# A change to a kernel

A Trainium2 kernel in raw Bass. Each change is traced through the code before it is run; then its result is given, and at the end why.

## The inputs

From the reference program:

~~~python
D_MODEL = 1024
BATCH = 1
SEQ = 256
DEPTH = 2
PLE_DIM = 256
R_HEADS = 4
R_DK = 64
R_DV = 128
R_CHUNK = 128
ROPE_BASE = 10000.0
M_HEADS = 4
M_DK = 64
M_DV = 128
M_CHUNK = 64
M_CONV = 4
AB_MIX = R_HEADS * R_DV + M_HEADS * M_DV
AB_SIZES = (R_HEADS * R_DK, R_HEADS * R_DK, R_HEADS * R_DV, R_HEADS * R_DV,
            M_HEADS * M_DK, M_HEADS * M_DK, M_HEADS * M_DV, M_HEADS * M_DV,
            M_HEADS, M_HEADS)
AB_COLS = sum(AB_SIZES)
N_HEADS = 16
N_KV_GROUPS = 2
HEAD_DIM = 64
CMP_BLOCK = 32
CMP_STRIDE = 16
CMP_HIDDEN = 256
SLC_BLOCK = 64
N_SELECT = 16
WINDOW = 512
Q_BLOCK = 128
NSA_SIZES = (N_HEADS * HEAD_DIM,) + (N_KV_GROUPS * HEAD_DIM,) * 6 + (N_HEADS * 3,)
NSA_COLS = sum(NSA_SIZES)
D_FF = 2816
FFN_CONV = 3
NEG = -1e30
BIG = 1e30
EPS = 1e-6
GRID_W = 64
CTX_LEN = 256
N_EVEN = (DEPTH + 1) // 2
N_ODD = DEPTH // 2
FOURIER_GROUPS = 4
FOURIER_GROUP_DIM = 128
FOURIER_WIDTH = FOURIER_GROUPS * FOURIER_GROUP_DIM
CONV_GROUPS = 4
CONV_WIDTH = 512
def setup_inputs(seed=0):
    out = dict(first_inputs(seed))
    for name, value in second_inputs(seed + 1).items():
        if name != "x":
            out[name + "_2"] = value
    return out
def setup_inputs(seed=0):
    import zlib
    import numpy as np
    out = dict(_drawn_inputs(seed))
    spreads = {}
    factors = {'ab_conv_b': 4.736,
     'ab_ret_norm_g': 5.344,
     'ab_ig_b': 8.0,
     'ab_m_norm_g': 5.768,
     'nsa_norm_g': 7.436,
     'nsa_q_norm_g': 8.0,
     'nsa_k_norm_g': 8.0,
     'nsa_cmp_pos_k': 8.0,
     'nsa_gate_b': 6.603,
     'ffn_norm_g': 2.882,
     'ffn_conv_b': 4.158,
     'ple_norm_g': 4.304,
     'ple_gate_norm_g': 8.0,
     'ctx_2': 13.323,
     'b_mod_2': 5.339,
     'norm_mix_g_2': 7.407,
     'norm_ffn_g_2': 36.559,
     'q_norm_g_2': 64.0,
     'k_norm_g_2': 64.0,
     'sink_logit_2': 8.0,
     'b_router_g_2': 57.612,
     'b_router_e_2': 64.0,
     'nsa_cmp_pos_v': 5.985,
     'c_ctx_2': 2.701}
    for name, (base, spread) in spreads.items():
        noise = np.random.default_rng([zlib.crc32(name.encode()), seed]).standard_normal(out[name].shape)
        drawn = base * np.exp(spread * noise) if base else spread * noise
        out[name] = __import__('jax').numpy.asarray(drawn.astype(out[name].dtype))
    for name, factor in factors.items():
        out[name] = (out[name] * factor).astype(out[name].dtype)
    return out
~~~

## The kernel

This version passes the check below. Parts that the changes do not touch are left out, as marked.

~~~python
from contextlib import ExitStack
import numpy as np
import concourse.bass as bass
from concourse import mybir
F32 = mybir.dt.float32
I32 = mybir.dt.int32
U32 = mybir.dt.uint32
ALU = mybir.AluOpType
ACT = mybir.ActivationFunctionType
AXX = mybir.AxisListType.X
P = 128
D = 1024
T = 256
KC = D // P
# ... lines 15 to 18 left out
NC_CMP = (T - 32) // 16 + 1
NE = 32
FE = 512
CAP = 64
# ... lines 23 to 28 stand in the diff
        a = np.asarray(a, np.float64)
        full = np.zeros((P, a.shape[1]))
        full[:a.shape[0]] = a
        entries.append((name, full))
# ... lines 33 to 73 left out
    add("iota", np.broadcast_to(np.arange(P), (P, P)))
# ... lines 75 to 77 left out
    add("token", i[:, None] + P * np.arange(4)[None, :] - NO_TOKEN)
    late = ("ident", "eps", "ones", "up_to", "iota", "number_in_slot", "token", "axcos0", "axsin0", "band0", "axcos1", "axsin1", "band1")
# ... lines 80 to 98 left out
def param_table(x):
# ... lines 100 to 114 left out
    items += [(f"b_mod{i}{v}", pk(x["b_mod_2"][i, D * v:D * v + D])) for i in range(2) for v in range(6)]
# ... lines 116 to 131 left out
    def step(self, instr, *keys):
        instr.then_inc(self.sem, 1)
        self.n += 1
        for k in keys:
            assert (self.name, k) not in self.table or self.table[self.name, k] == self.n, k
            self.table[self.name, k] = self.n
        return instr
    def settle(self):
        self.eng.wait_ge(self.sem, self.n)
def build_program(nc, a, out, table, PARAM_AT, stop=None):
    ctx = ExitStack()
    with ctx:
# ... lines 144 to 147 left out
        X = sb("resid", 4 * D)[:, :].rearrange("p (t d) -> p t d", t=4)
        HTF = sb("normed_t", KC * 512)[:, :]
        HT = HTF.rearrange("p (k t) -> p k t", k=KC)
        XS = sb("scaled", 2 * D)[:, :].rearrange("p (t d) -> p t d", t=2)
        ring = sb("ring", RING * 4096)
        CST = sb("consts", CONST_AT["decay0"][0] + 7760)
        Z = sb("arena", 12288)
        GB = sb("rows_bcast", 2 * D)[:, :].rearrange("p (t d) -> p t d", t=2)
# ... lines 156 to 159 left out
        PS = ctx.enter_context(nc.psum_tensor("psum", [P, 8, 512], F32))
        slots = [ring[:, i * 4096:(i + 1) * 4096] for i in range(RING)]
        sems = {n: sem(f"{n}_done") for n in ("pe", "act", "dve", "pool")}
# ... lines 163 to 168 left out
        def cst(name, rows=P):
            o, n = CONST_AT[name]
            return CST[0:rows, o:o + n]
        ident = cst("ident")
        def upto(who, key):
            return table.get((who, key), 1)
# ... lines 175 to 187 left out
        on = lambda st: stop is None or order.index(st) <= order.index(stop)
# ... lines 189 to 205 left out
        def mod_tile(i, m_):
            w = a["w_mod_2"][i].rearrange("(p k) n -> p k n", k=KC)
            wtile(f"mod{i}.{m_}", (lambda s: s.rearrange("p (k n) -> p k n", k=4),
                                   w[:, 4 * (m_ % 2):4 * (m_ % 2) + 4, D * (m_ // 2):D * (m_ // 2) + D]))
        def ffn_tiles(i):
# ... lines 211 to 220 left out
            for d in range(6):
                nk = min(4, FC - 4 * d)
                wtile(f"ffn{i}.down{d}",
                      (lambda s, nk=nk: s[:, 0:nk * D].rearrange("p (c n) -> p c n", n=D),
# ... lines 225 to 278 left out
            for i in range(2):
                if moe_at[i] == n + 1:
                    before_moe[i] = list(last)
        def W(name):
# ... lines 283 to 288 stand in the diff
        rows_written = [sem(f"mod_rows{i}_written") for i in range(2)]
        modc_loaded = [sem(f"mod_columns{i}_loaded") for i in range(2)]
        gates_written = [sem(f"gate_rows{i}_written") for i in range(2)]
        gate_loaded = [sem(f"gate{j}_loaded") for j in range(4)]
# ... lines 293 to 337 left out
        def norm_table(ac, p):
            p.step(ac.activation(SM[0:1, 824:825], cst("eps", 1), ACT.Sqrt))
        def norm_act_tile(ac, p, name, t):
            p.step(ac.activation(XS[:, t % 2, :], X[:, t, :], ACT.Square, accum_out=SM[:, 800 + t:801 + t]))
            p.settle()
            p.step(ac.activation(SM[:, 804 + t:805 + t], SM[:, 800 + t:801 + t], ACT.Sqrt, bias=cst("eps"), scale=1.0 / D), f"{name}.rs{t}")
# ... lines 344 to 351 left out
        def norm_scale(dv, p, name, t):
# ... lines 353 to 355 left out
            p.step(dv.tensor_scalar(XS[:, t % 2, :], X[:, t, :], SM[:, 808 + t:809 + t], None, ALU.mult), f"{name}.xs{t}")
        def norm_dve(dv, p, name, tiles, g, shift=None, scaled=()):
# ... lines 358 to 362 left out
        def norm_columns(dv, p, name, tiles, g, shift=None):
            for t in tiles:
                for hf in range(1 if (name, t) in SHARED else 2):
                    dv.wait_ge(sems["pe"], upto("pe", f"{name}.tr{t}{hf}"))
                    if shift is not None:
# ... lines 368 to 373 left out
                        continue
# ... lines 375 to 410 left out
        def ab_pe(te):
# ... lines 412 to 474 left out
            def ml_scores(h):
# ... lines 476 to 479 left out
                p.step(pe.matmul(PS[:, 1, 0:256], cst(f"head{h}", 4), G4, start=True, stop=True), f"ml.gb{h}")
# ... lines 481 to 534 left out
        def ab_act(ac, p):
# ... lines 536 to 557 left out
            p.step(ac.activation(gates4[:, 256:512], gates4[:, 256:512], ACT.Ln, bias=cst("ones", 4)[:, 0:1]), "ab.ln")
# ... lines 559 to 603 left out
        def head_norm_sums(dv, p, tag):
            for t in range(2):
                dv.wait_ge(sems["act"], upto("act", f"{tag}.sq{t}"))
                p.step(dv.tensor_reduce(SR2[:, t, 0:4], h4(RTMP[:, 2 * t:2 * t + 2, :].rearrange("p a b -> p (a b)")), AXX, ALU.add))
# ... lines 608 to 617 left out
        def ab_dve(dv, p):
            norm_dve(dv, p, "n.ab", (0, 1), lambda t: g_ab)
            dv.wait_ge(consts_loaded, 16)
            for t in range(2):
# ... lines 622 to 624 left out
                cs = cst(f"cos{t}").unsqueeze(1).to_broadcast([P, 8, 32])
                sn = cst(f"sin{t}").unsqueeze(1).to_broadcast([P, 8, 32])
# ... lines 627 to 652 left out
            p.step(dv.tensor_tensor_scan(LN, cst("ones", 4), lf, 0.0, ALU.mult, ALU.add))
# ... lines 654 to 659 left out
            def ret_decay(h):
                dv.wait_ge(sems["pe"], upto("pe", f"ret.s{h}"))
                p.step(dv.tensor_tensor(PB[:, h, :], PS[:, h % 2, 0:384], cst(f"decay{h}"), ALU.mult), f"ret.p{h}")
# ... lines 663 to 678 left out
            def ml_causal(h):
# ... lines 680 to 682 left out
                p.step(dv.tensor_tensor(PB[:, h, :], PS[:, 0, 0:384], cst("causal_mul"), ALU.mult), f"ml.ps{h}")
# ... lines 684 to 732 left out
            for t in range(2):
                for n in range(2):
# ... lines 735 to 737 left out
                    xr = X[:, t, 512 * n:512 * n + 512]
# ... lines 739 to 762 left out
        def mod_sum(te, i, v):
            te.eng.wait_ge(sems["dve"], upto("dve", f"mod{i}.{2 * v + 1}.used"))
            te.take(3, "dve", f"mod{i}.row{v}")
            for r in range(2):
                for h in range(2):
                    g = 32 * (2 * r + h)
                    m = te.eng.matmul(PS[g:g + 32, 3, :], cst("ones")[:, 0:32], MACC[:, v % 2, r, 512 * h:512 * h + 512], start=True, stop=True)
# ... lines 770 to 775 left out
        def mod_row_act(ac, i, v):
            ac.wait_ge(sems["dve"], upto("dve", f"mod{i}.row{v}"))
            for r in range(2):
                ac.dma_start(mod_dram[i, r, D * v:D * v + D].rearrange("(h n) -> h n", h=2), MROW[64 * r:64 * r + 64:32, :])\
                    .then_inc(rows_written[i], 16)
        def mod_columns_pool(po, i):
            po.wait_ge(rows_written[i], 32 * 6)
            for r in range(2):
                po.dma_start(MODC[:, i, r], mod_dram[i, r].rearrange("(v p k) -> p v k", v=6, p=P)).then_inc(modc_loaded[i], 16)
            po.wait_ge(sems["dve"], upto("dve", f"mod{i}.col"))
            for v in (2, 5):
                for r in range(2):
                    po.dma_start(mod_dram[i, r, D * v:D * v + D].rearrange("(p k) -> p k", p=P), MODC[:, i, r, v, :])\
# ... lines 789 to 803 left out
        DOWN_V = GB[:, 0, 0:512]
# ... lines 805 to 821 left out
        def ffn_pe(te, i):
# ... lines 823 to 834 left out
            def taken(which, reader):
                te.take(DOWN_BANK[which], *reader)
            def down(d):
                te.weights(f"ffn{i}.down{d}")
                for j in (2 * d, 2 * d + 1):
                    first = j % 2 == 0
                    pe.wait_ge(sems["dve"], upto("dve", f"ffn{i}.g{2 * j + 1}"))
                    if j == 0:
                        taken(1, ("act", f"ffn{i}.v"))
                        taken(2, ("dve", f"ffn{i}.x11"))
# ... lines 845 to 849 left out
                    if j == 0:
                        taken(7, ("dve", f"ffn{i}.x21"))
                        taken(5, ("dve", f"ffn{i}.x22"))
# ... lines 853 to 856 left out
                    if j == 0:
                        taken(6, ("dve", f"ffn{i}.u2"))
                        taken(4, ("dve", f"ffn{i}.res11"))
                    product(6, (j,))
                    product(4, (j,))
                    if j == 0:
                        taken(3, ("dve", f"ffn{i}.res10"))
# ... lines 864 to 1135 left out
        NST = Z[:, 11862:12102]
# ... lines 1137 to 1401 left out
        def nsa_dve(dv, p):
# ... lines 1403 to 1509 left out
            st = [NST[:, 100 + 32 * t:116 + 32 * t] for t in range(2)]
# ... lines 1511 to 1552 left out
            for w in range(n + 2):
                for u in range(2):
                    if w < n:
# ... lines 1556 to 1560 left out
                        for a_ in range(2):
                            o, q = L * a_, 16 * (w // 4) + 8 * a_ + 2 * (w % 4) + u
                            p.step(dv.tensor_tensor_reduce(NB[w % 3][:, u, o:o + L], PS[:, 2 * (w % 2) + u, o:o + L],
                                                           cst("causal_add")[:, P * (1 - t):256], -1.0, 3e38, ALU.add, ALU.min, NMX[:, q:q + 1]),
# ... lines 1565 to 1594 left out
            for t in range(2):
                for n in range(2):
# ... lines 1597 to 1599 left out
                    xr = X[:, t, 512 * n:512 * n + 512]
# ... lines 1601 to 1614 left out
        ET2 = {"a": quarter(Z[:, 5120:6144]), "c": quarter(GB[:, 0, :]), "h": quarter(Z[:, 8192:9216]), "b": quarter(GB[:, 0, :])}
        ET3 = {"a": quarter(Z[:, 6144:7168]), "c": quarter(GB[:, 1, :]), "h": quarter(Z[:, 9216:10240]), "b": quarter(GB[:, 1, :])}
# ... lines 1617 to 1633 left out
        def em_pe(te):
# ... lines 1635 to 1698 left out
            for n in range(9):
                if n < 8:
                    s_, g = n // 4, n % 4
                    te.take(4 + n % 2, "act", f"em.fx{n}")
                    for t2 in range(2):
                        m = pe.matmul(PS[:, 4 + n % 2, 0:256], EA[:, 2 * s_ + t2, P * g:P * g + P], cst(f"dft{t2}"), start=t2 == 0, stop=t2 == 1)
                    p.step(m, f"em.f{n}")
                if n >= 1:
# ... lines 1707 to 1711 left out
                    pe.matmul(PS[:, 6 + v % 2, 0:256], cst("dft_cos"), EFX[:, v % 2, 0:256], start=True, stop=False)
                    p.step(pe.matmul(PS[:, 6 + v % 2, 0:256], cst("dft_nsin"), EFX[:, v % 2, 256:512], start=False, stop=True), f"em.g{v}")
# ... lines 1714 to 1771 left out
        def residual(dv, p, tag, who, src, t, n, gate, key, buf):
            xr = X[:, t, 512 * n:512 * n + 512]
# ... lines 1774 to 1776 left out
        def em_dve(dv, p):
# ... lines 1778 to 1892 left out
            def plain(q):
                dv.wait_ge(sems["pe"], upto("pe", f"em.o2{q}"))
                residual(dv, p, "em", "pe", PS[:, OUT_BANK[1][q], :], q, 0, GB[:, 0, :], f"em.res0{q}", RES[:, q, :])
# ... lines 1896 to 1899 left out
            def block_out(which, q, part, t, n, key):
                summed(which, q, part, RES[:, q, :], key)
                p.settle()
                residual(dv, p, "em", "pe", RES[:, q, :], t, n, GB[:, t // 2, :], f"em.res{n}{t}", RES[:, q, :])
# ... lines 1904 to 2062 left out
        def at_dve(dv, p):
# ... lines 2064 to 2068 left out
            def head_norm(key, src, ng, o, g, free):
                dv.wait_ge(sems["act"], upto("act", key + ".sq"))
                s = WST[:, o:o + ng]
                p.step(dv.tensor_reduce(s, WSQ[:, 0:64 * ng].rearrange("p (h e) -> p h e", h=ng), AXX, ALU.add))
# ... lines 2073 to 2083 left out
            def rotate(t, ng, dsts, key):
                x = WN[:, 0:64 * ng].rearrange("p (h a s e) -> p h a s e", h=ng, a=2, s=2)
                b = lambda c: cst(c).rearrange("p (a e) -> p a e", a=2).unsqueeze(1).to_broadcast([P, ng, 2, 16])
# ... lines 2087 to 2121 left out
            for w in range(n + 2):
                for u in range(2):
                    if w < n:
# ... lines 2125 to 2129 left out
                        p.step(dv.tensor_tensor_reduce(WB[w % 3][:, u, :], PS[:, 2 * (w % 2) + u, :], cst(f"band{t}"), -1.0, WNS[:, h:h + 1],
# ... lines 2131 to 2159 left out
            for t in range(2):
                for n in range(2):
# ... lines 2162 to 2164 left out
                    residual(dv, p, "at", "pe", PS[:, 4 + 2 * t + n, :], t, n, GB[:, 0, :], f"at.res{n}{t}", RES[:, t % 2, :])
# ... lines 2166 to 2172 left out
        DEAD = CST[:, CONST_AT["decay0"][0]:][:, 0:7760]
        ROUTER = PRM[:, 0:288].rearrange("p (k n) -> p k n", k=8)
        TOKEN_IN = DEAD[:, 7680:7744].rearrange("p (c t) -> p c t", c=PAIRS)
        SLOT_GATE = DEAD[:, 7744:7760]
# ... lines 2177 to 2183 left out
        class Experts:
            def __init__(self, layer, nt, following):
                self.l, self.nt, self.following = layer, nt, following
                self.lanes = 2 if nt == 4 else 4
                self.cap, self.groups = P // self.lanes, NE // self.lanes
                self.tiles = 3 * NE
                self.over_row = cst("iota") if nt == 4 else DEAD[:, 3456:3456 + CAP]
# ... lines 2191 to 2194 left out
                self.xm_written = s("inputs_written")
# ... lines 2196 to 2199 left out
                self.free = "yx" if nt == 2 else "yc"
                self.unit_bank = [(5, 0, 1)[i % 3] for i in range(2 * nt)]
                self.selected = s("over_selection_steps")
                self.picked, self.xa = s("over_rows_picked"), s("over_rows_copied")
                self.t1, self.m1, self.t2, self.m2 = s("over_rows_turned"), s("over_hidden_ready"), s("over_hidden_turned"), s("over_block_ready")
                self.xt, self.sl, self.y = s("over_rows_t_copied"), s("over_silu_done"), s("over_block_copied")
                self.h, self.g = s("over_hidden_copied"), s("over_gated_done")
# ... lines 2207 to 2212 stand in the diff
                own = [slots[slot_of[n]] for n in self.owners]
                mid, top = Z[:, 4096:8192], Z[:, 8192:12288]
                rest = DEAD[:, 2944:3584]
                if nt == 4:
                    self.homes = ["free", "own0", "own1", "own2", "own4", "own3", "top", "mid", "normed"]
                    self.slots = [DEAD[:, 3584:7680], own[0], own[1], own[2], own[4], own[3], top, mid, HTF]
                    self.YW = [DEAD[:, 0:1024], DEAD[:, 1024:2048]]
                    self.turned, self.hidden_t, self.pick_at = DEAD[:, 2048:3072], XSF[:, 0:512], DEAD[:, 3072:3584]
                else:
                    at_tables = CST[:, CONST_AT["axcos0"][0]:][:, 0:4096]
                    self.homes = ["free", "own0", "own1", "own2", "mid", "top", "tables", "own3", "own4", "parts", "normed"]
                    parts = [X[:, 2:4, :].rearrange("p t d -> p (t d)"), GB[:, 1, :], Z[:, 2048:3072]]
                    self.slots = [DEAD[:, 3584:7680], own[0], own[1], own[2], mid, top, at_tables, own[3], own[4], parts, HTF]
                    self.YW = [XSF[:, 0:1024], XSF[:, 272:400]]
# ... lines 2227 to 2233 left out
                self.PICK = self.pick_at.rearrange("p (t n) -> p t n", t=nt)
# ... lines 2235 to 2245 left out
                self.OHW = self.YW[1][:, 0:64 * nt].rearrange("p (t k e) -> p t k e", t=nt, k=2)
                self.FIRST = R[:, 560:560 + self.lanes * nt].rearrange("p (t h) -> p t h", t=nt)
                self.SEL = XSF[:, 1280:1280 + P * nt].rearrange("p (t h r) -> p t h r", t=nt, h=self.lanes)
                self.TM = SM[:, 256:256 + 64 * nt].rearrange("p (t k e) -> p t k e", t=nt, k=2)
# ... lines 2250 to 2252 left out
                self.HR = (self.YW[0] if nt == 4 else rest)[:, 0:2 * self.cap * nt].rearrange("p (t k r) -> p t k r", t=nt, k=2)
# ... lines 2254 to 2258 left out
                self.rk, self.qq, self.st, self.sl_, self.ov = [q(i, 2 * nt).rearrange("p (t k) -> p t k", t=nt) for i in range(7, 12)]
# ... lines 2260 to 2279 left out
            def load_weights(self, sp, n):
# ... lines 2281 to 2284 left out
                elif home == "free":
                    if self.l:
                        sp.wait_ge(sems["pe"], upto("pe", moe[0].done_with(moe[0].last_in(0))))
                elif home in ("tables", "parts"):
                    sp.wait_ge(sems["dve"], upto("dve", "at.y3"))
                elif home == "normed":
                    sp.wait_ge(sems["pe"], upto("pe", f"{self.L}.xmt{self.nt - 1}1"))
                elif home == "mid":
                    sp.wait_ge(sems["dve"], upto("dve", "em.res03" if self.nt == 4 else "at.y3"))
                elif home == "top" and self.nt == 4:
                    sp.wait_ge(sems["pe"], upto("pe", "em.out0.used"))
                elif home == "top":
# ... lines 2297 to 2323 left out
            def sp(self, sp, tiles):
# ... lines 2325 to 2333 left out
                with sp.If(n > 0):
                    sp.dma_start(self.OXM[:, 0:self.nt, :], xm_dram[0:P * self.nt, :].rearrange("(t p) d -> p t d", p=P)).then_inc(self.o_rows, 16)
                    with sp.Fori(0, n) as j:
                        sp.wait_ge(self.y, j + 1)
                        e = sp.value_load(OVF[0:1, bass.ds(j, 1)], min_val=0, max_val=NE - 1)
                        for k in range(3):
                            src = self.w[k][bass.ds(e, 1)].rearrange("a (p k) n -> p (a k n)", p=P)
# ... lines 2341 to 2345 left out
                    load_tile(sp, name, parts)
            def pe_turn(self, te, c):
                pe, p, L, b = te.eng, te.p, self.L, c % 2
                pe.wait_ge(self.rows_in[b], 16 * (c // 2) + 16 * b)
# ... lines 2350 to 2356 stand in the diff
                for hf in range(2):
                    for j in range(4):
                        m = pe.transpose(PS[:, hf, P * j:P * j + P], XG[:, b, 512 * hf + P * j:512 * hf + P * j + P], ident)
                    p.step(m, f"{L}.turn{hf}.{c}")
# ... lines 2361 to 2369 left out
            def pe_hidden(self, te, c, q):
# ... lines 2371 to 2376 left out
                for k in range(KC):
                    if (q, k) == (0, 4):
                        pe.wait_ge(sems["dve"], upto("dve", f"{L}.xt1.{c}"))
                    for h in range(self.lanes):
                        r = slice(self.cap * h, self.cap * h + self.cap)
# ... lines 2382 to 2385 left out
            def pe_out(self, te, c):
                pe, p, L = te.eng, te.p, self.L
                last = c == self.groups - 1
                ending = last and self.nt == 2
                if ending:
                    pe.matmul(PS[:, 6, 0:384], ident, CST[:, 0:384], start=True, stop=True)
                pe.wait_ge(sems["dve"], upto("dve", f"{L}.prod.{c}"))
# ... lines 2393 to 2399 stand in the diff
                self.loaded(pe, c, 2)
                pe.wait_ge(sems["act"], upto("act", f"{L}.hgt.{c}"))
                def product(n, rows_):
                    if c >= 1 and 0 in rows_:
                        pe.wait_ge(sems["dve"], upto("dve", f"{L}.{self.free}{n}.{c - 1}"))
                    for j in rows_:
                        for h in range(self.lanes):
                            r = slice(self.cap * h, self.cap * h + self.cap)
                            m = pe.matmul(PS[r, 6 + n, :], self.HGT[:, j, r], self.weights(c, 2, h, D * j + 512 * n, 512),
# ... lines 2409 to 2411 left out
                if ending:
# ... lines 2413 to 2419 left out
                elif last:
# ... lines 2421 to 2428 left out
            def pe_combine(self, te, c, part):
                pe, p, L = te.eng, te.p, self.L
                pe.wait_ge(sems["dve"], upto("dve", f"{L}.pick.{c}"))
                for i in part:
                    t, n = self.units[i]
                    pe.wait_ge(sems["dve"], upto("dve", f"{L}.{('yx', 'yc')[t // 2]}{n}.{c}"))
                    if i >= 3:
                        pe.wait_ge(sems["dve"], upto("dve", f"{L}.add{i - 3}.{c}"))
                    elif i == 1 and self.nt == 2:
                        pe.wait_ge(sems["act"], upto("act", f"{L}.xt0.{min(c + 1, self.groups - 1)}"))
                    elif i and c + 2 < self.groups:
                        wait(pe, *(("act", f"{L}.xt0.{c + 2}") if i == 1 else ("dve", f"{L}.xt1.{c + 2}")))
                    m = pe.matmul(PS[:, self.unit_bank[i], :], self.PICK[:, t, :], self.YW[t // 2][:, 512 * n:512 * n + 512], start=True, stop=True)
                    p.step(m, f"{L}.sum{i}.{c}")
            def pe_slot_gates(self, te):
# ... lines 2444 to 2446 left out
                for t, k in choices:
                    for h in range(self.lanes):
                        m = pe.matmul(PS[self.cap * h:self.cap * h + self.cap, 5, 0:self.groups], self.HR[:, t, k, :], self.OHW[:, t, k, h::self.lanes],
                                      start=(t, k) == choices[0], stop=(t, k) == choices[-1])
                p.step(m, f"{L}.gates")
            def pe(self, te):
# ... lines 2453 to 2501 left out
                ones, blocks = cst("ones")[:, 0:P], PS[:, b, 0:32 * (nt + 1)].rearrange("p (t e) -> p t e", e=NE)
                pe.matmul(blocks, cst("up_to"), self.CT, start=True, stop=False)
# ... lines 2504 to 2515 left out
                for t, k in choices:
                    for h in range(self.lanes):
                        m = pe.matmul(PS[self.cap * h:self.cap * h + self.cap, 5, 0:self.groups], self.HR[:, t, k, :], self.OHT[:, t, k, h::self.lanes],
                                      start=(t, k) == choices[0], stop=(t, k) == choices[-1])
                p.step(m, f"{L}.lists")
                for c in range(self.groups):
# ... lines 2522 to 2526 left out
                            pe.matmul(PS[:, 6, :], ident, CST[:, 0:512], start=True, stop=True)
                    self.pe_hidden(te, c, 1)
                    late = self.nt == 2 and c == 0
                    if c + 1 < self.groups and not late:
# ... lines 2531 to 2537 stand in the diff
                        n = pe.value_load(OVF[0:1, 16:17], min_val=0, max_val=15)
                    self.pe_out(te, c)
                    if late:
                        self.pe_turn(te, 1)
# ... lines 2542 to 2596 left out
            def act(self, ac, p, after):
# ... lines 2598 to 2633 left out
                ac.activation(SM[0:1, 831:832], cst("ones", 1)[:, 0:1], ACT.Copy).then_inc(self.y, 1)
# ... lines 2635 to 2649 left out
                p.step(ac.activation(SM[0:1, 830:831], cst("ones", 1)[:, 0:1], ACT.Copy), f"{L}.stored")
# ... lines 2651 to 2663 left out
            def dve(self, dv, p):
                L, nt, l, cap, last = self.L, self.nt, self.l, self.cap, self.groups - 1
                def do(instr, *key):
                    p.step(instr, *key)
                    p.settle()
# ... lines 2669 to 2680 left out
                iota = cst("iota")[:, 0:NE]
                bc = lambda v, n: v.unsqueeze(2).to_broadcast([P, v.shape[1], n])
                gl, el = self.LG[:, :, 0:4], self.LG[:, :, 4:36]
                i4 = iota[:, 0:4].unsqueeze(1).to_broadcast([P, nt, 4])
                do(dv.tensor_reduce(self.gm, gl, AXX, ALU.max))
                do(dv.tensor_tensor(self.GO, gl, bc(self.gm, 4), ALU.is_equal))
                do(dv.scalar_tensor_tensor(out=self.GO, in0=self.GO, scalar=-64.0, in1=i4, op0=ALU.mult, op1=ALU.add))
                do(dv.tensor_reduce(self.tmp, self.GO, AXX, ALU.min))
                do(dv.tensor_tensor(self.GO, self.GO, bc(self.tmp, 4), ALU.not_equal))
# ... lines 2690 to 2697 left out
                for t in range(nt):
                    p.step(dv.max_index(EIDX[:, 8 * t:8 * t + 8], self.M8[:, t], el[:, t]))
                p.settle()
                do(dv.tensor_copy(self.IF, EIDX[:, 0:8 * nt].rearrange("p (t n) -> p t n", t=nt)))
                do(dv.tensor_tensor(self.OH, self.IF[:, :, 0:2].unsqueeze(3).to_broadcast([P, nt, 2, NE]),
                                    iota.unsqueeze(1).unsqueeze(1).to_broadcast([P, nt, 2, NE]), ALU.is_equal))
                do(dv.tensor_tensor(self.CT[:, 0:nt, :], self.OH[:, :, 0, :], self.OH[:, :, 1, :], ALU.add), f"{L}.ct")
# ... lines 2705 to 2709 left out
                def in_slots(hot, numbers):
                    n = numbers.shape[2]
                    if nt == 4:
                        return dv.tensor_tensor(hot, numbers.unsqueeze(3).to_broadcast([P, nt, n, cap]),
                                                cst("number_in_slot").unsqueeze(1).unsqueeze(1).to_broadcast([P, nt, n, cap]), ALU.is_equal)
                    every = [P, nt * n, 8, 4]
                    number_in_slot = cst("iota")[:, 1:33].rearrange("p (b a) -> p a b", b=4)
                    return dv.tensor_tensor(hot.rearrange("p t n (a b) -> p (t n) a b", b=4),
                                            numbers.rearrange("p t n -> p (t n)").unsqueeze(2).unsqueeze(3).to_broadcast(every),
                                            number_in_slot.unsqueeze(1).to_broadcast(every), ALU.is_equal)
                p.step(dv.tensor_tensor(self.OHT, self.OH, cst("token")[:, 0:nt].unsqueeze(2).unsqueeze(3).to_broadcast([P, nt, 2, NE]), ALU.mult))
                dv.wait_ge(sems["pe"], upto("pe", f"{L}.rank"))
                rank = PS[:, 4, 0:32 * nt].rearrange("p (t e) -> p t e", t=nt)
                do(dv.tensor_tensor(self.FIRST, rank[:, :, 0:self.lanes], self.CT[:, 0:nt, 0:self.lanes], ALU.mult))
                p.step(in_slots(self.SEL, self.FIRST), f"{L}.sel")
                do(dv.tensor_tensor(self.TM, self.OH, per_choice(rank.unsqueeze(2)), ALU.mult))
                do(dv.tensor_reduce(self.rk, self.TM, AXX, ALU.add))
                p.step(in_slots(self.HR, self.rk), f"{L}.hot")
# ... lines 2728 to 2730 left out
                do(dv.tensor_scalar(LIST[:, 0:self.groups], PS[:, 5, 0:self.groups], float(NO_TOKEN), None, ALU.add), f"{L}.list")
                for t in range(nt):
                    p.step(dv.tensor_scalar(TOKEN_IN[:, 0:self.groups, t], PS[:, 5, 0:self.groups], float(NO_TOKEN - P * t), None, ALU.add))
                dv.wait_ge(sems["act"], upto("act", f"{L}.gexp"))
                do(dv.tensor_reduce(self.gv, self.G2, AXX, ALU.add))
                do(dv.reciprocal(self.gv, self.gv))
                dv.wait_ge(sems["act"], upto("act", f"{L}.dexp"))
                do(dv.tensor_scalar(self.tmp, self.g0, 1.0, None, ALU.add))
                do(dv.reciprocal(self.tmp, self.tmp))
                do(dv.tensor_tensor(self.tmp, self.tmp, self.gv, ALU.mult))
                do(dv.tensor_copy(self.GW[:, :, 0:1], self.tmp.unsqueeze(2)))
                do(dv.tensor_tensor(self.GW[:, :, 1:2], self.tmp.unsqueeze(2), self.g0.unsqueeze(2), ALU.mult))
                p.step(dv.tensor_tensor(self.OHW, self.OH, four(self.GW, NE), ALU.mult), f"{L}.ohw")
                BIG = 1.5 * 2 ** 23
                c_if = self.IF[:, :, 0:2]
                p.step(dv.tensor_scalar(self.EX, self.CNT, -1.0 - (cap - 1) / 2, 1.0 / cap, ALU.add, ALU.mult))
                do(dv.tensor_scalar(self.qq, self.rk, -(cap + 1) / 2, 1.0 / cap, ALU.add, ALU.mult))
                p.step(dv.tensor_scalar(self.EX, self.EX, BIG, None, ALU.add))
                do(dv.tensor_scalar(self.qq, self.qq, BIG, None, ALU.add))
                p.step(dv.tensor_scalar(self.EX, self.EX, -BIG, 0.0, ALU.add, ALU.max))
                do(dv.tensor_scalar(self.qq, self.qq, -BIG, None, ALU.add))
                do(dv.tensor_tensor_scan(self.END, cst("ones")[:, 0:32], self.EX, 0.0, ALU.mult, ALU.add))
                do(dv.tensor_tensor(self.STA, self.END, self.EX, ALU.subtract))
                p.step(dv.tensor_tensor(self.TM, self.OH, per_choice(self.STA.unsqueeze(1).unsqueeze(1)), ALU.mult))
                p.step(dv.scalar_tensor_tensor(out=self.rk, in0=self.qq, scalar=-float(cap), in1=self.rk, op0=ALU.mult, op1=ALU.add))
                p.step(dv.scalar_tensor_tensor(out=self.sl_, in0=self.qq, scalar=float(NE - 1), in1=c_if, op0=ALU.add, op1=ALU.subtract))
                do(dv.tensor_scalar(self.ov, self.qq, 1.0, None, ALU.min))
                do(dv.tensor_reduce(self.st, self.TM, AXX, ALU.add))
                do(dv.tensor_tensor(self.st, self.st, self.sl_, ALU.add))
                do(dv.tensor_tensor(self.st, self.st, self.ov, ALU.mult))
                do(dv.tensor_tensor(self.st, self.st, c_if, ALU.add))
                do(dv.scalar_tensor_tensor(out=self.rb, in0=self.st, scalar=float(cap), in1=self.rk, op0=ALU.mult, op1=ALU.add))
                dv.tensor_scalar(self.rb, self.rb, -float(cap * NE + 1), None, ALU.add).then_inc(self.selected, 1)
                do(dv.tensor_copy(self.EO[:, 16:17], self.END[0:1, 31:32]))
                do(dv.tensor_copy(GWK[:, 0:2 * nt].rearrange("p (t k) -> p t k", t=nt), self.GW))
                do(dv.tensor_tensor(self.EC, self.END[0:1].unsqueeze(1).to_broadcast([1, 16, 32]),
                                    iota[0:1, 0:16].unsqueeze(2).to_broadcast([1, 16, 32]), ALU.is_le))
# ... lines 2768 to 2779 stand in the diff
                    xr = X[:, t, 512 * n:512 * n + 512]
                    p.step(dv.tensor_tensor(xr, xr, PS[:, self.unit_bank[i], :], ALU.add), f"{L}.add{i}.{c}", *keys)
                for c in range(self.groups):
                    early = 0 if nt == 4 or c == 0 else 2 if c < last else 4
# ... lines 2784 to 2789 left out
                    if c + 1 < self.groups and not late:
                        self.dve_xt(dv, p, c + 1)
                    if c == 0:
                        dv.wait_ge(sems["pe"], upto("pe", f"{L}.gates"))
# ... lines 2794 to 2807 stand in the diff
                        if (c, n, nt) == (last, 0, 2):
                            add(c, 0)
                            add(c, 1)
                    if late:
                        self.dve_xt(dv, p, 1)
                with dv.If(n_over > 0):
                    if nt == 2:
                        dv.tensor_scalar(self.over_row, cst("iota")[:, 0:CAP], float(cap), float(NO_TOKEN), ALU.is_ge, ALU.mult).then_inc(self.over_row_made, 1)
                        dv.wait_ge(self.over_row_made, 1)
                        dv.tensor_tensor(self.over_row, self.over_row, cst("iota")[:, 0:CAP], ALU.add).then_inc(self.over_row_made, 1)
                        dv.wait_ge(self.over_row_made, 2)
                    with dv.Fori(0, n_over) as j:
                        dv.wait_ge(self.selected, 6 * j + 1)
                        dv.tensor_tensor(self.ohit, four(self.rb, CAP), row_of(self.over_row, CAP), ALU.is_equal).then_inc(self.selected, 1)
                        dv.wait_ge(self.selected, 6 * j + 2)
                        dv.tensor_tensor(self.OS, self.ohit[:, :, 0, :], self.ohit[:, :, 1, :], ALU.add).then_inc(self.selected, 1)
                        dv.tensor_scalar(self.rb, self.rb, -float(cap), None, ALU.add).then_inc(self.selected, 1)
# ... lines 2825 to 2834 left out
                        for i, (t, h) in enumerate(self.units):
                            dv.wait_ge(self.made, 2 * nt * j + i + 1)
                            cols = slice(512 * h, 512 * h + 512)
                            dv.tensor_tensor(self.OUT, PS[:, (5, 0)[i % 2], :], GB[:, t // 2, cols], ALU.mult).then_inc(self.added, 1)
                            dv.wait_ge(self.added, 4 * nt * j + 2 * i + 1)
                            dv.tensor_tensor(X[:, t, cols], X[:, t, cols], self.OUT, ALU.add).then_inc(self.added, 1)
# ... lines 2841 to 2855 left out
            def pool(self, po):
                L = self.L
                for t in range(self.nt):
                    po.wait_ge(sems["act"], upto("act", f"{L}.xm{t}0"))
                    po.wait_ge(sems["act"], upto("act", f"{L}.xm{t}1"))
                    po.dma_start(xm_dram[P * t:P * t + P, :], XM[:, t, :]).then_inc(self.xm_written, 16)
                po.wait_ge(sems["dve"], upto("dve", f"{L}.list"))
                po.wait_ge(self.xm_written, 16 * self.nt)
                for c in range(1, self.groups):
# ... lines 2865 to 2870 stand in the diff
                po.dma_start(GB[:, r, :], mod_dram[layer, r:r + 1, D * v:D * v + D].to_broadcast([P, D])).then_inc(gate_loaded[j], 16)
        @block.sync
        def _(sp):
            sp.dma_start(X[:, 0:2, :], a["x"].rearrange("o (t p) d -> p (o t) d", p=P)).then_inc(x_loaded, 16)
            sp.dma_start(CST[:, 0:P + 1], a["consts"][:, 0:P + 1]).then_inc(ident_loaded, 16)
            sp.dma_start(PRM[:, :], a["params"]).then_inc(params_loaded, 16)
            for i_, (name, parts) in enumerate(stream[:moe_at[0]]):
# ... lines 2878 to 2880 left out
                if i_ == 8:
                    sp.dma_start(X[:, 2:4, :], a["ctx_2"].rearrange("o (t p) d -> p (o t) d", p=P)).then_inc(ctx_loaded, 16)
# ... lines 2883 to 2888 left out
            for n in range(2):
                for t in range(2):
                    sp.wait_ge(sems["dve"], upto("dve", (f"moe1.x{t}" if n else "moe1.left") if on("out") else "end"))
                    cols = slice(512 * n, 512 * n + 512)
                    sp.dma_start(out[0, P * t:P * t + P, cols], X[:, t, cols]).then_inc(out_sem, 16)
            sp.wait_ge(out_sem, 64)
        @block.gpsimd
        def _(po):
            p = Progress("pool", sems["pool"], po, table)
            po.wait_ge(ring_sem[slot_of["ab.mqk"]], need["ab.mqk"])
            for i in range(2):
                po.dma_start(GB[:, i, :], a["ple_norm_g"][i:i + 1, :].to_broadcast([P, D])).then_inc(emb_sem[i], 16)
            if on("mod"):
                mod_columns_pool(po, 0)
                mod_columns_pool(po, 1)
                for i in range(2):
                    po.wait_ge(gates_written[i], 16 * 4)
                po.wait_ge(sems["pe"], upto("pe", "em.b.used"))
                gate_rows(po, 0, 0, 2)
            if on("moe0"):
                po.wait_ge(sems["dve"], upto("dve", "em.res03"))
                gate_rows(po, 1, 0, 5)
                moe[0].pool(po)
            if on("at"):
                po.wait_ge(sems["dve"], upto("dve", "moe0.end"))
                gate_rows(po, 2, 1, 2)
            if on("out"):
                po.wait_ge(sems["dve"], upto("dve", "at.res11"))
                gate_rows(po, 3, 1, 5)
                moe[1].pool(po)
# ... lines 2919 to 3005 left out
def kernel(**inputs):
# ... lines 3007 to 3010 left out
    for _ in range(2):
        nc = _bacc.Bacc("TRN2", target_bir_lowering=False, num_devices=1, dynamic_dma_scratch_size=2048)
        arrays, aps = {}, {}
        for name, v in {**inputs, "consts": CONST, "params": params}.items():
            v = np.ascontiguousarray(v)
            arrays[f"in_{name}"] = v
            aps[name] = nc.dram_tensor(f"in_{name}", v.shape, mybir.dt.from_np(v.dtype), kind="ExternalInput").ap()
        out = nc.dram_tensor("out_0", (1, T, D), F32, kind="ExternalOutput").ap()
# ... lines 3019 to 3021 left out
~~~

## The check

Each version is built for the chip and then run in the instruction-level simulator with its race detector on. The run must end, and the outputs must be finite and agree with the reference within bounds. A version can fail by a data race, a semaphore race, a deadlock, NaN or inf, wrong values, a read of memory that it has not written, or a refusal by the build. The simulator fills memory that was never written with NaN and refuses most reads of bytes that still belong to an earlier tile. The race detector takes semaphore waits and drains, with what follows from them, as order. Queue order serves between TensorE's matmuls and transposes, except in the row-tile case below; on another engine it does not order a compute instruction's write after an earlier compute instruction's read, whatever the distance. It also counts as data races, when nothing orders them, two engines on one PSUM bank and 32-partition quadrant, reads included; two matmuls from different row tiles of one tiling mode into one bank and quadrant; and two Pool instructions in which different Q7 cores both read or both write the same 16 partitions, the cores being counted from each operand's start partition. A wait on an engine's compute instruction covers its earlier compute instructions. Most reads of SBUF or PSUM bytes last written under another tensor's name are refused, padding included.

## Change 1, to the kernel above

~~~diff
--- before.py
+++ after.py
@@ -23,6 +23,7 @@
 RING = 5
 PAIRS = NE // 2
 NO_TOKEN = 16384
+ASIDE = 3
 def constant_table():
     entries = []
     def add(name, a):
@@ -283,6 +284,7 @@
             return slots[slot_of[name]]
         mod_dram = nc.dram_tensor("mod_rows", (2, 2, 6 * D), F32, kind="Internal").ap()
         xm_dram = nc.dram_tensor("expert_inputs", (4 * P, D), F32, kind="Internal").ap()
+        aside_dram = nc.dram_tensor("outputs_aside", (ASIDE * P, D), F32, kind="Internal").ap()
         OVF, EIDX = sb("overflow_blocks", 20, I32), sb("expert_index", 32, U32)
         GWK = sb("choice_gates", 8)
         LIST = sb("token_of_slot", PAIRS, I32)
@@ -2207,6 +2209,10 @@
                 self.slots_turned, self.slots_of = s("over_slots_turned"), s("over_slots_copied")
                 self.block, self.made, self.added = s("over_outputs_copied"), s("over_sums_ready"), s("over_sums_added")
                 self.o_loaded, self.o_rows = s("over_loaded"), s("over_inputs_loaded")
+                self.aside = ASIDE if nt == 4 else 0
+                self.aside_written, self.aside_in = [s(f"aside{i}_written") for i in range(self.aside)], s("aside_rows_in")
+                self.aside_steps = [(t, k) for t in range(nt) for k in range(2)] if nt == 4 else []
+                self.STAGE, self.AIDX = Z[:, 2048:3072], EIDX
                 self.w = [a[f"w{j}_2"][layer] for j in (1, 3, 2)]
                 self.rb = RB[:, 0:2 * nt].rearrange("p (t k) -> p t k", t=nt)
                 self.owners = sorted((n for n in before_moe[layer]), key=[n for n, _ in stream].index)
@@ -2350,7 +2356,7 @@
                 if c >= 1:
                     pe.wait_ge(sems["act"], upto("act", f"{L}.xt0.{c - 1}"))
                     pe.wait_ge(sems["dve"], upto("dve", f"{L}.xt1.{c - 1}"))
-                if c >= 3:
+                if c >= 3 and c - 3 >= self.aside:
                     pe.wait_ge(sems["dve"], upto("dve", f"{L}.add{2 * self.nt - 1}.{c - 3}"))
                 if c >= 2 and self.nt == 2:
                     pe.wait_ge(sems["dve"], upto("dve", f"{L}.add1.{c - 2}"))
@@ -2393,7 +2399,7 @@
                 for j in range(4):
                     m = pe.transpose(PS[:, 4, P * j:P * j + P], HP[:, j::4], ident)
                 p.step(m, f"{L}.hidt.{c}")
-                if c >= 1 and not ending:
+                if c - 1 >= self.aside and not ending:
                     self.pe_combine(te, c - 1, (2 * self.nt - 2, 2 * self.nt - 1))
                 if ending:
                     pe.matmul(PS[:, 6, 0:384], ident, CST[:, 0:384], start=True, stop=True)
@@ -2531,7 +2537,7 @@
                         self.pe_turn(te, c + 1)
                     if c == 0:
                         self.pe_slot_gates(te)
-                    elif self.nt == 4:
+                    elif self.nt == 4 and c - 1 >= self.aside:
                         self.pe_combine(te, c - 1, range(2 * self.nt - 2))
                     if c == 1:
                         pe.wait_ge(sems["dve"], upto("dve", L + ".over"))
@@ -2768,12 +2774,34 @@
                 do(dv.tensor_reduce(self.EO[:, 0:16], self.EC, AXX, ALU.add))
                 do(dv.tensor_scalar(self.EO[:, 0:16], self.EO[:, 0:16], float(NE - 1), None, ALU.min))
                 do(dv.tensor_copy(OVF[0:1, 0:17], self.EO[:, 0:17]), L + ".over")
+                if self.aside:
+                    for t in (0, 2):
+                        hits = self.TM.rearrange("p t k e -> p (t k e)").rearrange("p (t k r) -> p t k r", t=2, k=2)
+                        do(dv.tensor_tensor(hits, self.HR[:, t:t + 2], cst("iota")[:, 1:1 + cap].unsqueeze(1).unsqueeze(1).to_broadcast([P, 2, 2, cap]),
+                                            ALU.mult))
+                        do(dv.tensor_reduce(self.st[:, t:t + 2], hits, AXX, ALU.add))
+                    p.step(dv.tensor_scalar(self.qq, self.st, 0.0, float(NO_TOKEN), ALU.is_equal, ALU.mult))
+                    do(dv.scalar_tensor_tensor(out=self.st, in0=c_if, scalar=float(cap), in1=self.st, op0=ALU.mult, op1=ALU.add))
+                    do(dv.scalar_tensor_tensor(out=self.AIDX[:, 0:2 * nt].rearrange("p (t k) -> p t k", t=nt), in0=self.st, scalar=-1.0, in1=self.qq,
+                                               op0=ALU.add, op1=ALU.add), f"{L}.aside_at")
                 def weighted(c, n, kind):
                     if kind == 0:
                         dv.wait_ge(sems["pe"], upto("pe", f"{L}.out{n}.{c}"))
                     cols = slice(512 * n, 512 * n + 512)
                     p.step(dv.scalar_tensor_tensor(out=self.YW[kind][:, cols], in0=PS[:, 6 + n, :], scalar=SLOT_GATE[:, c:c + 1],
                                                    in1=GB[:, kind, cols], op0=ALU.mult, op1=ALU.mult), f"{L}.{('yx', 'yc')[kind]}{n}.{c}")
+                def aside(c, n):
+                    if n == 0 and c >= 2:
+                        dv.wait_ge(self.aside_written[c - 2], 16)
+                    dv.wait_ge(sems["pe"], upto("pe", f"{L}.out{n}.{c}"))
+                    p.step(dv.tensor_scalar(self.YW[c % 2][:, 512 * n:512 * n + 512], PS[:, 6 + n, :], SLOT_GATE[:, c:c + 1], None, ALU.mult),
+                           f"{L}.yc{n}.{c}")
+                def take_aside(i):
+                    t, k = self.aside_steps[i]
+                    dv.wait_ge(self.aside_in, 16 * i + 16)
+                    do(dv.tensor_tensor(self.STAGE, self.STAGE, GB[:, t // 2, :], ALU.mult))
+                    do(dv.tensor_tensor(X[:, t, :], X[:, t, :], self.STAGE, ALU.add))
+                    p.step(dv.memset(self.STAGE, 0.0), f"{L}.taken{i}")
                 def add(c, i, *keys):
                     t, n = self.units[i]
                     dv.wait_ge(sems["pe"], upto("pe", f"{L}.sum{i}.{c}"))
@@ -2794,14 +2822,26 @@
                         p.step(dv.tensor_copy(SLOT_GATE[:, 0:self.groups], PS[:, 5, 0:self.groups]))
                         p.settle()
                         dv.wait_ge(gate_loaded[1 + 2 * l], 32 - 16 * l)
-                    else:
+                    elif c - 1 >= self.aside:
                         for i in range(early, 2 * nt):
                             add(c - 1, i)
-                    p.step(dv.tensor_tensor(self.PICK[:, 0:nt, :], cst("iota").unsqueeze(1).to_broadcast([P, nt, P]),
-                                            TOKEN_IN[:, c, 0:nt].unsqueeze(2).to_broadcast([P, nt, P]), ALU.is_equal), f"{L}.pick.{c}")
+                    if self.aside and c == 1:
+                        dv.wait_ge(self.xm_written, 16 * nt)
+                        p.step(dv.memset(self.STAGE, 0.0), f"{L}.taken-1")
+                    if 0 <= c - self.aside - 1 < len(self.aside_steps):
+                        take_aside(c - self.aside - 1)
+                    if c >= self.aside:
+                        p.step(dv.tensor_tensor(self.PICK[:, 0:nt, :], cst("iota").unsqueeze(1).to_broadcast([P, nt, P]),
+                                                TOKEN_IN[:, c, 0:nt].unsqueeze(2).to_broadcast([P, nt, P]), ALU.is_equal), f"{L}.pick.{c}")
                     if c == 1:
                         n_over = dv.value_load(OVF[0:1, 16:17], min_val=0, max_val=15)
+                    if self.aside and c == self.aside:
+                        for written in self.aside_written:
+                            dv.wait_ge(written, 16)
                     for n in range(2):
+                        if c < self.aside:
+                            aside(c, n)
+                            continue
                         for kind in range(nt // 2):
                             if (c, n, kind) != (last, 1, 1):
                                 weighted(c, n, kind)
@@ -2865,6 +2905,20 @@
                     po.wait_ge(sems["pe"], upto("pe", f"{L}.turn1.{max(c - 2, 0)}"))
                     po.indirect_dma_start(XG[:, c % 2, :], None, xm_dram[:, :], bass.IndirectOffsetOnAxis(ap=LIST[:, c:c + 1], axis=0),
                                           bounds_check=4 * P - 1, oob_is_err=False).then_inc(self.rows_in[c % 2], 16)
+                    if 0 <= c - 3 < self.aside:
+                        po.wait_ge(sems["dve"], upto("dve", f"{L}.yc1.{c - 3}"))
+                        po.dma_start(aside_dram[P * (c - 3):P * (c - 3) + P, :], self.YW[(c - 3) % 2]).then_inc(self.aside_written[c - 3], 16)
+                    i = c - 2 - self.aside
+                    if 0 <= i < len(self.aside_steps):
+                        t, k = self.aside_steps[i]
+                        if i == 0:
+                            for written in self.aside_written:
+                                po.wait_ge(written, 16)
+                            po.wait_ge(sems["dve"], upto("dve", f"{L}.aside_at"))
+                        po.wait_ge(sems["dve"], upto("dve", f"{L}.taken{i - 1}"))
+                        po.indirect_dma_start(self.STAGE, None, aside_dram[:, :],
+                                              bass.IndirectOffsetOnAxis(ap=self.AIDX[:, 2 * t + k:2 * t + k + 1], axis=0),
+                                              bounds_check=self.aside * P - 1, oob_is_err=False).then_inc(self.aside_in, 16)
         moe = [Experts(0, 4, "n.mix1" if on("at") else None), Experts(1, 2, None)] if on("moe0") else None
         def gate_rows(po, j, layer, v):
             for r in range(2 - layer):
~~~

### Trace

1. Hunks in order.
- `ASIDE = 3`.
- `aside_dram`, 384 rows of 1024 floats.
- In `Experts`: `self.aside`, three `aside_written` semaphores, `aside_in`, eight `aside_steps`, `STAGE` = `Z[:, 2048:3072]`, and `AIDX`, which is `EIDX`.
- `pe_turn`: the `add7` wait applies only where `c - 3 >= self.aside`.
- `pe_out` and `pe`: the combines of groups 0 to 2 are gone.
- `dve`: index arithmetic on `TM`, `st`, `qq`, `AIDX`, then `aside`, `take_aside` and the changed loop over `YW`, `STAGE`, `PICK`.
- `pool`: three stores to `aside_dram` and eight gathers into `STAGE`.

2. Layer 1 has `self.aside` = 0. The conditions become `c >= 3`, `c >= 1` and `c - 1 >= 0`. `aside_steps` is empty, and `0 <= c - 3 < 0` is false. Layer 1 is therefore unchanged.

3. Are the row indices right? Layer 0 has 2 lanes, cap 64 and 16 groups. `OHT[:, t, k, h::self.lanes]` puts expert e = 2c + h in group c, on partitions 64h + r. The row in `aside_dram` is 128c + 64h + r = 64e + r. `HR` is one-hot in r, and `iota[:, 1:65]` holds 1 to 64, so the reduction gives r + 1, or 0 outside the slots. Then 64e + (r + 1) - 1 is that row, even if `number_in_slot` is permuted. Experts 6 and up give at least 384, above the bound 383. A zero adds 16384 and is skipped too. The values are right.

4. Shapes: `TM` has 256 elements and `hits` has 2·2·64 = 256. `st[:, t:t+2]` is [P, 2, 2], which matches the reduction. `HR` occupies the first 512 columns of `YW[0]`, and the first write to `YW[0]` comes in the loop, after `wait_ge(... "gates")`. The index reads of `HR` come before it in DVE code and each is followed by a settle.

5. Ordering in the index block, line by line. `do` issues, counts and then settles; `p.step` alone only counts.
- For t = 0 and 2: `do(hits)`, then `do(reduce into st)`. Both settle, so the second `hits` write follows the finished first reduction.
- `p.step(dv.tensor_scalar(self.qq, self.st, 0.0, float(NO_TOKEN), ALU.is_equal, ALU.mult))` reads `st`. No settle follows.
- `do(dv.scalar_tensor_tensor(out=self.st, in0=c_if, scalar=float(cap), in1=self.st, ...))` writes the same `st`. Its settle comes after it.
- Question: does anything make this write wait for the preceding read? Both are on VectorE, there is no `wait_ge` between them, and there is no drain instruction. The check does not let queue order place a write after an earlier read on this engine. The Trainium skill's VectorE page treats the per-op flush as a start-to-start gap and not as a visibility fence, so it supplies no wait either.
- The operands are the same bytes: `st` is one slice, [P, 4, 2], read whole and written whole. This is an unordered read and write.

6. Does another line happen to close it? The last settle before the pair is that of the t = 2 reduction, whose count excludes the `qq` instruction. The later settle inside `do` covers `qq`, but only after the `st` write has been issued. Nearby unsettled pairs differ: the `rk` and `sl_` steps both read `qq` and write distinct slices, and `ov` then reads `qq` as well. None of them overwrites what an unsettled neighbour reads. The new pair stays open.

7. The rest of the protocol, briefly. The pool at c = 3, 4, 5 stores groups 0, 1, 2 after `yc1.0`, `yc1.1`, `yc1.2`. DVE at c = 2 waits on `aside_written[0]` before reusing `YW[0]`, and at c = 3 waits on all three before `weighted`. The pool at c = 5 needs `turn1.3`, which PE issues in its iteration 2, and `yc1.2`, from DVE iteration 2. No cycle results.

8. Gather i is issued at pool trip i + 5, after `turn1.{i+3}` and `taken{i-1}`; DVE takes it at c = i + 4. For i = 0, trip 5 precedes DVE's c = 4. For i = 3, trip 8 needs `turn1.6`, from PE iteration 5, after `add7.3`, from DVE iteration 4, and DVE takes it at c = 7. For i = 7, trip 12 needs `taken6`, from c = 10, and DVE takes it at c = 11. XG gather 13 follows, and turn 13 is in PE iteration 12. This too is free of a cycle.

9. Does `aside_in` admit a wrong increment? Gather i + 1 waits for `taken{i}`, which follows DVE's wait for 16i + 16, so only one gather is in flight. Each `aside_written` has one DMA.

10. PSUM: the combines use banks 5, 0, 1, and turns write 0 and 1. With no sums for groups 0 to 2, the dropped `add7` waits guard nothing; turn 6 still waits for `add7.3`. Products wait on `yc{n}.{c-1}`, which `aside` provides under the same key. Pick 4 follows the adds of group 3, which wait for the sums that read `PICK`.

11. `STAGE` is zeroed at c = 1 after all xm stores, so skipped gather rows read as zero. `take_aside` settles after each multiply and add, and its memset follows a settle. Some other users of `Z[:, 2048:3072]` stand in left-out lines and are not judged. `EIDX` was read by a settled copy before `AIDX` overwrites it.

12. Weighing: indices, DMA waits and trip counts hold. The `qq` read of `st` followed directly by an in-place write of `st` is unordered on every schedule, in layer 0, ahead of the expert loop. Values would probably still be right, but the race detector should report this pair. The forecast is a data race.

Verdict before the run: it fails with a data race (chance of passing: 9 in 100).

### Result

The version passed the check. It also gave the right result on a Trainium2 chip.

## Why change 1 passed

A near version failed with a semaphore race:

~~~text
SemaphoreRace: DVE (I-4425) waits for semaphore $152 moe0_aside_written >= 16, which can be met by Pool (I-843) (incremented it to 16) and also by Pool (I-849) (incremented it to 32): on hardware the wait may pass after either.
~~~

From that version to this one:

~~~diff
--- before.py
+++ after.py
@@ -2211,5 +2211,5 @@
                 self.o_loaded, self.o_rows = s("over_loaded"), s("over_inputs_loaded")
                 self.aside = ASIDE if nt == 4 else 0
-                self.aside_written, self.aside_in = s("aside_written"), s("aside_rows_in")
+                self.aside_written, self.aside_in = [s(f"aside{i}_written") for i in range(self.aside)], s("aside_rows_in")
                 self.aside_steps = [(t, k) for t in range(nt) for k in range(2)] if nt == 4 else []
                 self.STAGE, self.AIDX = Z[:, 2048:3072], EIDX
@@ -2793,5 +2793,5 @@
                 def aside(c, n):
                     if n == 0 and c >= 2:
-                        dv.wait_ge(self.aside_written, 16 * (c - 1))
+                        dv.wait_ge(self.aside_written[c - 2], 16)
                     dv.wait_ge(sems["pe"], upto("pe", f"{L}.out{n}.{c}"))
                     p.step(dv.tensor_scalar(self.YW[c % 2][:, 512 * n:512 * n + 512], PS[:, 6 + n, :], SLOT_GATE[:, c:c + 1], None, ALU.mult),
@@ -2837,5 +2837,6 @@
                         n_over = dv.value_load(OVF[0:1, 16:17], min_val=0, max_val=15)
                     if self.aside and c == self.aside:
-                        dv.wait_ge(self.aside_written, 16 * self.aside)
+                        for written in self.aside_written:
+                            dv.wait_ge(written, 16)
                     for n in range(2):
                         if c < self.aside:
@@ -2907,10 +2908,11 @@
                     if 0 <= c - 3 < self.aside:
                         po.wait_ge(sems["dve"], upto("dve", f"{L}.yc1.{c - 3}"))
-                        po.dma_start(aside_dram[P * (c - 3):P * (c - 3) + P, :], self.YW[(c - 3) % 2]).then_inc(self.aside_written, 16)
+                        po.dma_start(aside_dram[P * (c - 3):P * (c - 3) + P, :], self.YW[(c - 3) % 2]).then_inc(self.aside_written[c - 3], 16)
                     i = c - 2 - self.aside
                     if 0 <= i < len(self.aside_steps):
                         t, k = self.aside_steps[i]
                         if i == 0:
-                            po.wait_ge(self.aside_written, 16 * self.aside)
+                            for written in self.aside_written:
+                                po.wait_ge(written, 16)
                             po.wait_ge(sems["dve"], upto("dve", f"{L}.aside_at"))
                         po.wait_ge(sems["dve"], upto("dve", f"{L}.taken{i - 1}"))
~~~

The most fragile place is the reuse of `YW[0]`: DVE fills it for group 0, Pool stores it to `aside_dram`, and DVE writes it again for group 2. `dv.wait_ge(self.aside_written[c - 2], 16)` guards that reuse, and only the store of group 0 increments that semaphore.

The near version waited at c = 2 for `aside_written` >= 16 on one shared semaphore. The message names two increments, to 16 and to 32; they are likely the stores of groups 0 and 1. Store 1 needs `yc1.1`, which comes before DVE's wait, so both can be in flight. Store 2 needs `yc1.2`, which follows it. The rule comes from the message, and the Trainium skill's DMA page agrees: with two DMAs on one semaphore, one's early completions can fill the other's count. DVE could then overwrite `YW[0]` while store 0 still reads it (not run).

`aside_in` stays shared safely, since gather i + 1 waits for `taken{i}`.

The suspected `st` pair was not reported. Likely reason: the second instruction itself reads the bytes it overwrites. No message states how the detector treats it.

The trace in hindsight. The forecast of step 12 went wrong; it and step 6 built on step 5: "This is an unordered read and write." The forecast took the stated rule on a write after an earlier read as certain to fire for `qq` reading `st`, followed by `out=self.st ... in1=self.st`. It did not ask whether the in-place form changes the case. The printed line shows that the writer reads the same `[P, 4, 2]` slice, and the PSUM page calls VectorE's queue strict FIFO. The VectorE page describes a flush after each op, but adds that a next op that is not held starts earlier, so the flush alone settles nothing here. The VectorE page's warning in this area is measured for a read after a write. The chip run was also right. The printed code still does not prove the detector's exemption, so low confidence was due, not "on every schedule".

Step 9 closed the real risk correctly, but briefly: it did not say that stores 0 and 1 can overlap. The trip counts in steps 7, 8 and 10 recount correctly. The passing version does contain the pair named in step 5.

To carry over. When DMAs store from alternating buffers, check for each buffer-reuse wait whether another DMA can increment the same semaphore before it without being ordered after the increments that the wait counts. Treat a VectorE read followed by an in-place update of the same elements as an uncertain race, not a certain one.
